# A change to a kernel

A Trainium2 kernel in Tile for eight cores. Each change is traced through the code before it is run; then its result is given, and at the end why.

## The inputs

From the reference program:

~~~python
D_MODEL = 1024
BATCH = 1
SEQ = 1024
DEPTH = 2
GRID_W = 64
CTX_LEN = 256
CONV_DIM = 1024
CONV_WIDTH = 3
MLSTM_HEADS = 4
MLSTM_HEAD_DIM = 256
MLSTM_DIM = MLSTM_HEADS * MLSTM_HEAD_DIM
MLSTM_CHUNK = 64
MLSTM_K_SCALE = MLSTM_HEAD_DIM ** -0.5
NEG_INIT = -1e30
MLA_HEADS = 16
QK_NOPE_DIM = 128
QK_ROPE_DIM = 64
V_HEAD_DIM = 128
Q_LORA_RANK = 384
KV_LORA_RANK = 256
MLA_DIM = MLA_HEADS * V_HEAD_DIM
MLA_SCALE = (QK_NOPE_DIM + QK_ROPE_DIM) ** -0.5
ROPE_BASE = 10000.0
Q_BLOCK = 128
EVEN_IN_SIZES = (CONV_DIM, CONV_DIM, CONV_DIM, CONV_DIM, MLSTM_DIM, MLSTM_DIM, MLSTM_DIM, MLSTM_DIM, MLSTM_DIM, 4 * MLSTM_HEADS)
EVEN_IN_DIM = 4 * CONV_DIM + 5 * MLSTM_DIM + 4 * MLSTM_HEADS
EVEN_MIX_DIM = CONV_DIM + MLSTM_DIM
ODD_IN_SIZES = (Q_LORA_RANK, KV_LORA_RANK, QK_ROPE_DIM, MLA_DIM)
ODD_IN_DIM = Q_LORA_RANK + KV_LORA_RANK + QK_ROPE_DIM + MLA_DIM
N_EVEN = (DEPTH + 1) // 2
N_ODD = DEPTH // 2
LN_EPS = 1e-5
RMS_EPS = 1e-6
_drawn_inputs = setup_float32
def setup_float32(seed: int = 0) -> dict:
    key = jax.random.key(0)
    ks = jax.random.split(key, 20)
    def nrm(k, shape, s):
        return jax.random.normal(k, shape, jnp.float32) * s
    i_bias = nrm(ks[10], (N_EVEN, 2, 1, MLSTM_HEADS), 0.1)
    f_bias = jnp.linspace(3.0, 6.0, MLSTM_HEADS, dtype=jnp.float32) + nrm(ks[11], (N_EVEN, 2, 1, MLSTM_HEADS), 0.1)
    return {
        'x': nrm(ks[0], (BATCH, SEQ, D_MODEL), 1.0),
        'c': nrm(ks[1], (BATCH, D_MODEL), 1.0),
        'ctx': nrm(ks[2], (BATCH, CTX_LEN, D_MODEL), 1.0),
        'c_ctx': nrm(ks[3], (D_MODEL,), 1.0),
        'mod_w': nrm(ks[4], (DEPTH, D_MODEL, 3 * D_MODEL), 0.5 * D_MODEL ** -0.5),
        'mod_b': nrm(ks[5], (DEPTH, 3 * D_MODEL), 0.01),
        'ln_g': 1.0 + nrm(ks[6], (DEPTH, D_MODEL), 0.01),
        'ln_b': nrm(ks[7], (DEPTH, D_MODEL), 0.01),
        'ev_w_in': nrm(ks[8], (N_EVEN, D_MODEL, EVEN_IN_DIM), D_MODEL ** -0.5),
        'ev_conv_w': nrm(ks[9], (N_EVEN, CONV_WIDTH, CONV_DIM), CONV_WIDTH ** -0.5),
        'ev_gate_b': jnp.concatenate([i_bias, f_bias], axis=2).reshape(N_EVEN, 4 * MLSTM_HEADS),
        'ev_w_out': nrm(ks[12], (N_EVEN, EVEN_MIX_DIM, D_MODEL), DEEPNORM_BETA * EVEN_MIX_DIM ** -0.5),
        'od_w_in': nrm(ks[13], (N_ODD, D_MODEL, ODD_IN_DIM), D_MODEL ** -0.5),
        'od_q_norm': 1.0 + nrm(ks[14], (N_ODD, Q_LORA_RANK), 0.01),
        'od_w_uq': nrm(ks[15], (N_ODD, Q_LORA_RANK, MLA_HEADS * (QK_NOPE_DIM + QK_ROPE_DIM)), Q_LORA_RANK ** -0.5),
        'od_kv_norm': 1.0 + nrm(ks[16], (N_ODD, KV_LORA_RANK), 0.01),
        'od_w_ukv': nrm(ks[17], (N_ODD, KV_LORA_RANK, MLA_HEADS * (QK_NOPE_DIM + V_HEAD_DIM)), KV_LORA_RANK ** -0.5),
        'od_w_out': nrm(ks[18], (N_ODD, MLA_DIM, D_MODEL), DEEPNORM_BETA * MLA_DIM ** -0.5),
    }
def setup_float32(seed=0):
    import zlib
    import numpy as np
    out = dict(_drawn_inputs(seed))
    spreads = {}
    factors = {'ln_g': 4.055,
     'ln_b': 4.193,
     'od_w_in': 2.99,
     'od_q_norm': 8.0,
     'od_w_uq': 8.0,
     'od_kv_norm': 8.0,
     'od_w_ukv': 2.959,
     'od_w_out': 3.004}
    for name, (base, spread) in spreads.items():
        noise = np.random.default_rng([zlib.crc32(name.encode()), seed]).standard_normal(out[name].shape)
        drawn = base * np.exp(spread * noise) if base else spread * noise
        out[name] = __import__('jax').numpy.asarray(drawn.astype(out[name].dtype))
    for name, factor in factors.items():
        out[name] = (out[name] * factor).astype(out[name].dtype)
    return out
def setup_inputs():
    return {k: jnp.asarray(v).astype(jnp.bfloat16) for k, v in setup_float32(0).items()}
~~~

## The kernel

This version passes the check below. Parts that the changes do not touch are left out, as marked.

~~~python
import math
import numpy as np
import concourse.bass as bass
from concourse import mybir
from concourse.kernels.custom_comms.mesh import (
    tile_mesh_allgather_device,
    tile_mesh_alltoall_device,
)
from concourse.replica_groups import get_cc_xor_peer_info
F32 = mybir.dt.float32
F32R = mybir.dt.float32r
F16 = mybir.dt.float16
BF = mybir.dt.bfloat16
AF = mybir.ActivationFunctionType
ALU = mybir.AluOpType
AX = mybir.AxisListType
GROUPS = [list(range(8))]
ALPHA = 4 ** 0.25
LN_EPS = 1e-5
RMS_EPS = 1e-6
MLA_SCALE = 192 ** -0.5
DBG = None
def input_shard_spec():
    a = ("core_a", "core_b", "hbm")
    return {
        "mod_w": (None, None, a),
        "mod_b": (None, a),
        "ev_conv_w": (None, None, a),
        "od_w_uq": (None, None, a),
        "od_w_ukv": (None, None, a),
    }
def dbg(name, ap):
    if DBG is not None:
        DBG(name, ap)
def const_tables():
    p = np.arange(128)
    ident = np.eye(128, dtype=np.float32)
    lower = (p[:, None] <= p[None, :]).astype(np.float32)
    upper = (p[:, None] >= p[None, :]).astype(np.float32)
    ones = np.ones((128, 128), np.float32)
    m0 = np.where(p[:, None] <= p[None, :], 0.0, 1e30).astype(np.float32)
    m1 = np.where(p[:, None] >= p[None, :], 0.0, 1e30).astype(np.float32)
    sel = np.zeros((128, 256), np.float32)
    sel[0, :128] = sel[2, :128] = 1.0
    sel[1, 128:] = sel[3, 128:] = 1.0
    return np.concatenate([ident, lower, upper, ones, m0, m1, sel], axis=1)
def bf16_bits(a):
    return (np.ascontiguousarray(a, np.float32).view(np.uint32) >> 16).astype(np.uint16)
def rope_tables():
    n = 1024
    t = np.arange(n)
    row = (t // 64).astype(np.float32)
    col = (t % 64).astype(np.float32)
    inv = (np.float32(10000.0) ** (-np.arange(16, dtype=np.float32) / np.float32(16))).astype(np.float32)
    ang = np.concatenate([row[:, None] * inv, col[:, None] * inv], axis=-1)
    return np.cos(ang).astype(np.float32), np.sin(ang).astype(np.float32)
def kernel(tc, ins, outs):
    nc = tc.nc
    V, S, G, T = nc.vector, nc.scalar, nc.gpsimd, nc.tensor
    SY = nc.sync
# ... lines 61 to 72 left out
    def dma(out, in_, eng=None):
        return (eng or SY).dma_start(out=out, in_=in_)
    def ring(p):
        return tc.sbuf_pool(name=p, bufs=1, reuse_waits="tile")
    K_cm = tc.sbuf_pool(name="keep", bufs=1, side="left")
    K = K_cm.__enter__()
    srow = K.tile([64, 128], BF, name="srow")
    idf = K.tile([128, 128], F32, name="idf")
    ct = K.tile([128, 5 * 128 + 256], F32, name="ct")
    ident = idf[:]
# ... lines 83 to 86 left out
    identb = K.tile([128, 128], BF, name="identb")
    ident16 = K.tile([128, 128], F16, name="ident16")
    onesb = K.tile([128, 128], BF, name="onesb")
    onesr = K.tile([128, 128], F32R, name="onesr")
    gb16 = K.tile([128, 16], BF, name="gb16")
    scol = K.tile([128, 46], F32, name="scol")
    srow2 = K.tile([64, 128], BF, name="srow2")
    mods = [K.tile([128, 8, 6], F32, name=f"mods{l}") for l in range(2)]
    sc1 = [K.tile([128, 8, 2], F32, name=f"sc1_{l}") for l in range(2)]
    xoA = K.tile([128, 8, 160], F32, name="xoA")
    mixr = [K.tile([128, 8, 160], F16, name=f"mixr{i}") for i in range(2)]
    U_cm = tc.sbuf_pool(name="u", bufs=1, side="right")
    U = U_cm.__enter__()
    uhi = U.tile([128, 8, 1284], F16, name="uhi")
    ulo = U.tile([128, 8, 1284], F16, name="ulo")
    wev = [U.tile([128, 8, 128], BF, name=f"wev{i}") if i not in (2, 3) else None for i in range(10)]
    wvg = U.tile([128, 8, 132], BF, name="wvg")
    wg16 = U.tile([128, 8, 16], BF, name="wg16")
    A_cm = tc.sbuf_pool(name="st1", bufs=1, side="left")
    A = A_cm.__enter__()
    q32 = A.tile([128, 1280], F32, name="q32")
    k32 = A.tile([128, 1280], F32, name="k32")
    own = A.tile([128, 2, 1280], F16, name="own")
    oth = A.tile([128, 2, 1280], F16, name="oth")
    to = A.tile([128, 1280], F16, name="to")
    c16 = A.tile([128, 1280], F16, name="c16")
    v16 = A.tile([128, 10, 128], F16, name="v16")
    gts = A.tile([128, 2, 10, 2], F32, name="gts")
    mixc = A.tile([128, 8, 160], F16, name="mixc")
    mixm = A.tile([128, 8, 160], F16, name="mixm")
    bcol = A.tile([128, 10, 2], F32, name="bcol")
    btmp = A.tile([128, 10, 4], F32, name="btmp")
    hb = A.tile([128, 10, 2], F32, name="hb")
    PP_cm = tc.psum_pool(name="pp", bufs=1)
    PP = PP_cm.__enter__()
    def pw(dt=F32, n=512):
        return PP.tile([128, n], dt, name="w", bufs=3)
    def ps_(dt=F32, n=512):
        return PP.tile([128, n], dt, name="s", bufs=2)
    def sm(shape, dt=F32):
        return PP.tile(shape, dt, name="sm", bufs=1)
    B_cm = tc.sbuf_pool(name="st0", bufs=1, side="left")
    B = B_cm.__enter__()
    xT = B.tile([128, 8, 1280], BF, name="xT")
    modw = [B.tile([128, 8, 384], BF, name=f"modw{l}") for l in range(2)]
# ... lines 132 to 141 left out
    for n in range(5):
        t = B.tile([128, 2, 1024], BF, name="xn", bufs=4)
# ... lines 144 to 148 left out
    SECS = [4, 5, None, None, 1, 2, 0, 3, 7, 8]
    def load_wev(i):
        dma(wev[i][:], wsrc[:, :, bass.ds(SECS[i] * 1024 + pid * 128, 128)])
# ... lines 152 to 154 left out
    xo = B.tile([128, 2, 1024], BF, name="xn", bufs=4)
# ... lines 156 to 169 left out
    gb = A.tile([128, 4], F32, name="gb")
# ... lines 171 to 181 left out
    th = B.tile([128, 16], F32, name="th")
    S.activation(th[:], scol[:, 0:16], AF.Tanh, scale=0.5)
    sl = B.tile([128, 16], F32, name="sl")
    V.scalar_tensor_tensor(sl[:], th[:], 1.0, scol[:, 0:16], ALU.add, ALU.mult)
    V.tensor_single_scalar(sl[:], sl[:], 0.5, ALU.mult)
    crhs = B.tile([128, 8, 4], F16, name="crhs")
# ... lines 188 to 190 left out
    def mod_layer(l):
        w = modw[l]
        ps = sm([128, 3, 4])
# ... lines 194 to 196 left out
        t = B.tile([128, 3, 4], F32, name=f"modt{l}")
        V.tensor_copy(t[:], ps[:])
        m = B.tile([128, 3, 2], F32, name=f"modm{l}")
# ... lines 200 to 209 left out
        pt = pw(BF, 1024)
# ... lines 211 to 218 left out
    CH = ((1, 0, 256), (0, 256, 768), (0, 768, 1280))
# ... lines 220 to 228 left out
    def lows(ci):
        v, a, b = CH[ci]
        for k in range(8):
            s_ = sc1[0][:, k, v : v + 1]
            if k in (1, 4, 7):
                tmp = B.tile([128, 512], F32, name="lotmp", bufs=2)
                S.activation(tmp[:, 0 : b - a], xT[:, k, a:b], AF.Copy, scale=s_)
                G.tensor_tensor(ulo[:, k, 4 + a : 4 + b], tmp[:, 0 : b - a], uhi[:, k, 4 + a : 4 + b], ALU.subtract)
                continue
            V.scalar_tensor_tensor(
                ulo[:, k, 4 + a : 4 + b], xT[:, k, a:b], s_, uhi[:, k, 4 + a : 4 + b], ALU.mult, ALU.subtract
            )
    def wide(i, precise, evac):
        for ci, (v, a, b) in enumerate(CH):
            ps = pw()
# ... lines 244 to 259 left out
    def th_half(i, out):
        def f(v, a, b, p, bc):
            V.tensor_single_scalar(hb[:, i, v : v + 1], bc, 0.5, ALU.mult)
            S.activation(out[:, a:b], p, AF.Tanh, bias=hb[:, i, v : v + 1], scale=0.5)
        return f
    def silu2(i, tz, zz):
        f = th_half(i, tz)
        def g_(v, a, b, p, bc):
            f(v, a, b, p, bc)
            S.activation(zz[:, a:b], p, AF.Identity, bias=bc)
            V.scalar_tensor_tensor(zz[:, a:b], tz[:, a:b], 1.0, zz[:, a:b], ALU.add, ALU.mult)
        return g_
# ... lines 272 to 274 left out
    for tag, k0, k1 in (("ph0", 0, 6), ("ph1", 6, 8)):
        po = PP.tile([128, 960], BF, name=tag, bufs=1)
# ... lines 277 to 286 left out
    bias_v = A.tile([128, 2, 132], F32, name="bias_v")
# ... lines 288 to 290 left out
    brow = A.tile([4, 132], F32, name="brow")
# ... lines 292 to 319 left out
    ab = A.tile([128, 2, 10], F32, name="ab")
# ... lines 321 to 324 left out
    lf = A.tile([128, 2, 10], F32, name="lf")
# ... lines 326 to 330 left out
    tot = A.tile([128, 2, 10], F32, name="tot")
    V.tensor_copy(tot[:], pf[:, 1])
    Fc = A.tile([128, 2, 10], F32, name="Fc")
# ... lines 334 to 337 left out
    ac = A.tile([128, 2, 10], F32, name="ac")
    V.tensor_tensor(ac[:], i_, Fc[:], ALU.subtract)
    def split(src, n, nm):
        parts = []
        cur = src
        for p_ in range(n):
            h = A.tile([128, 2, 10], BF, name=f"{nm}{p_}")
            V.tensor_copy(h[:], cur[:])
            parts.append(h)
            if p_ < n - 1:
                nx = A.tile([128, 2, 10], F32, name=f"{nm}r{p_}")
                V.tensor_tensor(nx[:], cur[:], h[:], ALU.subtract)
                cur = nx
        return parts
# ... lines 352 to 355 left out
    mv1 = mods[1][:].rearrange("p r (j v) -> p (r j) v", v=2)
    B_cm.__exit__(None, None, None)
    M_cm = tc.sbuf_pool(name="ml", bufs=1, side="left", reuse_waits="tile")
    M = M_cm.__enter__()
    neg = M.tile([128, 1], F32, name="neg")
    V.memset(neg[:], -1e30)
    Gb = [M.tile([128, 1280], F32, name=f"Gb{d}") for d in range(2)]
    gcol = M.tile([128, 2, 10], F32, name="gcol")
    Wd = [[None] * 10 for _ in range(2)]
    PIECES = (
# ... lines 366 to 368 left out
    den_in = M.tile([128, 2, 10], F32, name="den_in")
    dq = []
    Asd = [M.tile([128, 1280], F32, name=f"As{d}") for d in range(2)]
    Dcd = [M.tile([128, 1280], F32, name=f"Dc{d}") for d in range(2)]
    if True:
        for d in range(2):
            g, As, Dc = Gb[d], Asd[d], Dcd[d]
            init = neg[:]
            for group in PIECES[d]:
                pa = ps_()
                c = 0
                for a, b in group:
# ... lines 381 to 405 left out
                    else:
# ... lines 407 to 409 left out
                        elif b == 1280:
                            G.tensor_tensor(Dc[:, a : b - 1], g[:, a + 1 : b], g[:, a : b - 1], ALU.subtract)
                            G.tensor_tensor(Dc[:, b - 1 : b], g[:, 0:1], g[:, b - 1 : b], ALU.subtract)
                        else:
                            G.tensor_tensor(Dc[:, a:b], g[:, a + 1 : b + 1], g[:, a:b], ALU.subtract)
                    S.activation(Dc[:, a:b], Dc[:, a:b], AF.Exp)
    def ev_q(v, a, b, p, bc):
        V.tensor_scalar(q32[:, a:b], p, bc, 0.0625, ALU.add, ALU.mult)
        S.copy(own[:, 0, a:b], q32[:, a:b])
    def ev_k(v, a, b, p, bc):
        S.activation(k32[:, a:b], p, AF.Identity, bias=bc)
        V.tensor_copy(own[:, 1, a:b], k32[:, a:b])
    wide(0, True, ev_q)
    wide(1, True, ev_k)
    with tc.collective(replica_groups=GROUPS, shared_outs=[oth[:]], sems=1, stream="pair") as cc:
        (recv,) = cc.sems
# ... lines 426 to 432 left out
    for d in range(2):
        for t in range(10):
            gj = M.tile([128, 128], F32, name="dtmp", bufs=1)
            V.scalar_tensor_tensor(
                gj[:], Gb[d][:, t * 128 : t * 128 + 128], 1.0, ident, ALU.mult, ALU.mult, accum_out=gcol[:, d, t : t + 1]
            )
    for d in range(2):
        g, As, Dc = Gb[d], Asd[d], Dcd[d]
        nn = As
        qh = M.tile([128, 1280], BF, name=f"qh{d}")
        ql = M.tile([128, 1280], BF, name=f"ql{d}")
        dq.append((qh, ql))
        ninit = 0.0
        nin = M.tile([128, 4], F32, name="nin", bufs=2)
        for pi, (a, b) in enumerate([pc for group in PIECES[d] for pc in group]):
            G.tensor_tensor(As[:, a:b], As[:, a:b], k32[:, a:b], ALU.mult)
            if d == 0:
                V.tensor_tensor_scan(nn[:, a:b], Dc[:, a:b], As[:, a:b], ninit, ALU.mult, ALU.add)
                last = nn[:, b - 1 : b]
            else:
                rv = slice(b - 1, a - 1 if a else None, -1)
                V.tensor_tensor_scan(nn[:, rv], Dc[:, rv], As[:, rv], ninit, ALU.mult, ALU.add)
                last = nn[:, a : a + 1]
            V.tensor_copy(nin[:, pi : pi + 1], last)
            ninit = nin[:, pi : pi + 1]
            G.tensor_tensor(nn[:, a:b], nn[:, a:b], q32[:, a:b], ALU.mult)
            S.copy(qh[:, a:b], nn[:, a:b])
            G.tensor_tensor(ql[:, a:b], nn[:, a:b], qh[:, a:b], ALU.subtract)
        for j in range(10):
            ab_ = ac[:, d, seqpos[d][j] : seqpos[d][j] + 1]
            if d == 0:
                lo, hi = j * 128, 1280
                rng = [((j + 1) * 128, 1280)] if j < 9 else []
            elif j >= 2:
                lo, hi = 256, j * 128 + 128
                rng = [(256, j * 128)] if j > 2 else []
            else:
                lo, hi = 0, 1280
                rng = [(256, 1280)] + ([(0, 128)] if j == 1 else [])
            w = M.tile([128, hi - lo], F16, name=f"W{d}_{j}")
            Wd[d][j] = (w, lo)
            for x0, x1 in rng:
                S.activation(w[:, x0 - lo : x1 - lo], g[:, x0:x1], AF.Exp, bias=ab_, scale=-1.0)
            dt_ = M.tile([128, 128], F32, name="dtmp", bufs=1)
            V.scalar_tensor_tensor(dt_[:], g[:, j * 128 : j * 128 + 128], ab_, msk[d], ALU.subtract, ALU.add)
            S.activation(w[:, j * 128 - lo : j * 128 + 128 - lo], dt_[:], AF.Exp, scale=-1.0)
    def denominators():
        pd = sm([128, 2, 10])
        for d in range(2):
            for t in range(10):
                for p_, x in enumerate(dq[d]):
                    T.matmul(
                        pd[:, d, t : t + 1], x[:, t * 128 : t * 128 + 128], onesb[:, 0:1],
                        start=(p_ == 0), stop=(p_ == 1), skip_group_check=True,
                    )
        V.tensor_copy(den_in[:], pd[:])
        dall = M.tile([128, 8, 20], F32, name="dall")
# ... lines 490 to 492 left out
        em = M.tile([128, 2, 10], F32, name="em")
# ... lines 494 to 499 left out
        dsum = M.tile([128, 2, 10], F32, name="dsum")
        dv = dsum[:].rearrange("p d b -> p (d b)")
        dpair = M.tile([128, 2, 20], F32, name="dpair")
# ... lines 503 to 508 left out
        dbg("rec", dsum[:])
        return split(dsum, 2, "rs")
    hs = []
    for t0, t1 in ((0, 256), (256, 768), (768, 1280)):
        ph = [PP.tile([128, 512], F32, name=f"ph{d}", bufs=1) for d in range(2)]
        js = list(range(2)) if t0 == 0 else list(range(10))
        use = {}
        for d in range(2):
            lst = []
            for j in js:
# ... lines 519 to 521 left out
                elif j < 2 and t0 > 0:
                    x0, x1 = t0, t1
                else:
                    x0, x1 = t0, min(t1, a1)
                if x1 > x0:
                    lst.append((j, x0, x1))
            use[d] = {j: (x0, x1) for j, x0, x1 in lst}
        first = [True, True]
        for j in js:
            us = [use[d].get(j) for d in range(2)]
# ... lines 532 to 540 left out
            for d in range(2):
# ... lines 542 to 545 left out
                Pt = M.tile([128, 512], F16, name="Pt", bufs=3)
                V.tensor_tensor(Pt[:, 0 : x1 - x0], pS[:, x0 - t0 : x1 - t0], w[:, x0 - lo : x1 - lo], ALU.mult)
                last = j == max(use[d])
                T.matmul(
                    ph[d][:, x0 - t0 : x1 - t0], v16[:, j, :], Pt[:, 0 : x1 - x0],
                    start=first[d], stop=last, skip_group_check=True,
                )
                first[d] = False
# ... lines 554 to 556 left out
        hh = M.tile([128, 512], F16, name=f"hh{t0}")
        h1 = M.tile([128, 512], F16, name="h1")
        for d in range(2):
            pr = sm([128, 512])
            for t in range(t0 // 128, t1 // 128):
                for p_ in range(2):
                    T.matmul(
                        pr[:, t * 128 - t0 : t * 128 - t0 + 128], rp[p_][:, d, t : t + 1].to_broadcast([128, 128]),
                        identb[:], start=(p_ == 0), stop=(p_ == 1), skip_group_check=True,
                    )
            rb = M.tile([128, 512], F32, name="rb", bufs=1)
            S.copy(rb[:, 0:n], pr[:, 0:n])
            V.tensor_tensor((hh, h1)[d][:, 0:n], ph[d][:, 0:n], rb[:, 0:n], ALU.mult)
        V.tensor_tensor(hh[:, 0:n], hh[:, 0:n], h1[:, 0:n], ALU.add)
        hs.append(hh)
    lng0, lnb0, cwc, qnc, kvnc = scol[:, 22:30], scol[:, 30:38], scol[:, 38:41], scol[:, 41:44], scol[:, 44:46]
    cw5 = A.tile([128, 3], F32, name="cw5")
    V.tensor_single_scalar(cw5[:], cwc, 0.5, ALU.mult)
    pp = A.tile([128, 1283], F16, name="pp")
    G.memset(pp[:], 0.0)
    def ev_x(v, a, b, p, bc):
        o = 1 if v else 2
        V.scalar_tensor_tensor(pp[:, a + o : b + o], p, bc, c16[:, a:b], ALU.add, ALU.mult)
    wide(5, False, ev_x)
    cvo = A.tile([128, 1281], F16, name="cvo")
    V.tensor_single_scalar(cvo[:], pp[:, 1:1282], cw5[:, 1:2], ALU.mult)
    for tap, nm in ((0, "tz"), (2, "zz")):
        tp_ = A.tile([128, 1281], F16, name=nm)
        V.tensor_single_scalar(tp_[:], pp[:, tap : tap + 1281], cw5[:, tap : tap + 1], ALU.mult)
        V.tensor_tensor(cvo[:], cvo[:], tp_[:], ALU.add)
    bc16 = A.tile([128, 1280], F16, name="c16")
    def ev_b(v, a, b, p, bc):
        o = 0 if v else 1
        V.scalar_tensor_tensor(bc16[:, a:b], p, bc, cvo[:, a + o : b + o], ALU.add, ALU.mult)
    wide(6, False, ev_b)
    tz = A.tile([128, 1281], F16, name="tz")
    zz = A.tile([128, 1281], F16, name="zz")
    wide(7, False, silu2(7, tz, zz))
    for a, b, o_ in ((0, 256, mixc[:, :, 0:32]), (256, 1280, mixc[:, :, 32:160])):
        V.tensor_tensor(
            o_, zz[:, a:b].rearrange("p (s f) -> p s f", s=8), bc16[:, a:b].rearrange("p (s f) -> p s f", s=8), ALU.mult
        )
    dbg("mixc", mixc[:])
    tile_mesh_alltoall_device(tc, mixr[0][:], mixc[:], replica_groups=GROUPS)
    tz2 = A.tile([128, 1280], F16, name="tz")
    zz2 = A.tile([128, 1280], F16, name="zz")
    wide(9, False, silu2(9, tz2, zz2))
    V.scalar_tensor_tensor(to[:], to[:], 1.0, zz2[:], ALU.add, ALU.mult)
    U_cm.__exit__(None, None, None)
    for ti, (t0, t1) in enumerate(((0, 256), (256, 768), (768, 1280))):
        n = t1 - t0
        if t0 == 0:
            o_ = mixm[:, :, 0:32]
        else:
            s0 = (t0 - 256) // 128
            o_ = mixm[:, s0 : s0 + 4, 32:160]
        ns = o_.shape[1]
        V.tensor_tensor(
            o_, hs[ti][:, 0:n].rearrange("p (s f) -> p s f", s=ns),
            to[:, t0:t1].rearrange("p (s f) -> p s f", s=ns), ALU.mult,
        )
# ... lines 618 to 624 left out
    L_cm = tc.sbuf_pool(name="l1", bufs=1, side="left", reuse_waits="tile")
    L = L_cm.__enter__()
    PW_cm = tc.psum_pool(name="pl1", bufs=1, reuse_waits="tile")
    PW = PW_cm.__enter__()
    def pa_(dt=F32, n=512):
        return PW.tile([128, n], dt, name="a", bufs=3)
    def pb_(dt=F32, n=512):
        return PW.tile([128, n], dt, name="b", bufs=5)
    wout = R2.tile([128, 16, 1024], BF, name="wout")
# ... lines 634 to 639 left out
    wodA = R2.tile([128, 8, 704], BF, name="woda")
    dma(wodA[:], wodsrc[:, :, 0:704])
    wodZ = L.tile([128, 8, 2048], BF, name="wodz")
    krt = L.tile([128, 2, 128], F32, name="krt")
    dma(krt[:], kr_tab[:, :, bass.ds(pid * 128, 128)].rearrange("a p t -> p a t"))
    wuq = L.tile([128, 3, 384], BF, name="wuq")
    dma(wuq[:], ins["od_w_uq"][0, :, :].rearrange("(k p) c -> p k c", p=128))
    wukv = L.tile([128, 2, 512], BF, name="wukv")
    dma(wukv[:], ins["od_w_ukv"][0, :, :].rearrange("(k p) c -> p k c", p=128))
    wkr = L.tile([128, 2, 8, 128], BF, name="wkr")
    for o in (0, 64):
# ... lines 651 to 653 left out
    wrope = L.tile([128, 3, 128], BF, name="wrope")
    wswap = L.tile([128, 3, 128], BF, name="wswap")
    for h in range(2):
        b0 = 192 * h + 128
        G.tensor_copy(wrope[:, :, h * 64 : h * 64 + 64], wuq[:, :, b0 : b0 + 64])
        G.tensor_single_scalar(wswap[:, :, h * 64 : h * 64 + 32], wuq[:, :, b0 + 32 : b0 + 64], -1.0, ALU.mult)
        G.tensor_copy(wswap[:, :, h * 64 + 32 : h * 64 + 64], wuq[:, :, b0 : b0 + 32])
    cA = L.tile([128, 8, 2], F32, name="cA")
    cB = L.tile([128, 8, 2], F32, name="cB")
    V.tensor_single_scalar(sc1[1][:], mv1[:, 8:16, :], 1.0, ALU.add)
    V.tensor_tensor(cA[:], sc1[1][:], lng0.unsqueeze(2).to_broadcast([128, 8, 2]), ALU.mult)
    V.tensor_tensor(cB[:], sc1[1][:], lnb0.unsqueeze(2).to_broadcast([128, 8, 2]), ALU.mult)
    V.tensor_tensor(cB[:], cB[:], mv1[:, 0:8, :], ALU.add)
    MG = ((0, 3), (3, 6), (6, 8))
    py = [pa_() for _ in MG]
    for half in range(2):
        for gi, (m0, m1) in enumerate(MG):
            for m in range(m0, m1):
                for kk in range(8):
                    T.matmul(
                        py[gi][:, (m - m0) * 160 : (m - m0) * 160 + 160],
                        wout[:, half * 8 + kk, m * 128 : m * 128 + 128], mixr[half][:, kk, :],
                        start=(half == 0 and kk == 0 and m == m0), stop=(kk == 7), skip_group_check=True,
                    )
    G.tensor_copy(wodZ[0:1, 0:8:2, 0], mixr[1][0:1, 0, 0:4])
    for i in range(4):
        dma(wodZ[:, 2 * i : 2 * i + 2], wodsrc[:, 2 * i : 2 * i + 2, 704:2752])
    qt = L.tile([128, 2, 1024], F32, name="qt")
    dma(qt[:], q_tab[:, :, :].rearrange("a p t -> p a t"))
    lnbc, lnbc1 = [L.tile([128, 2, 1024], BF, name=f"lnbc{l}") for l in range(2)]
    for l, t in enumerate((lnbc, lnbc1)):
        for i, nm in enumerate(("ln_g", "ln_b")):
            dma(t[:, i], ins[nm][l : l + 1, :].to_broadcast([128, 1024]))
    gbc = L.tile([128, 1024], F32, name="gbc")
    for c in range(2):
        p_ = pb_()
        for m in range(4):
            T.matmul(
                p_[:, m * 128 : m * 128 + 128], mv1[:, 16 + 4 * c + m, 0:1].to_broadcast([128, 128]), ident,
                start=True, stop=True, skip_group_check=True,
            )
        S.copy(gbc[:, c * 512 : c * 512 + 512], p_[:])
    r = L.tile([128, 8, 160], F32, name="r")
    rb16 = L.tile([128, 8, 160], F32R, name="u32")
    sq = L.tile([128, 8, 160], F32R, name="sq")
    tc.keep_in_program_order(S.preload_act_table_set("natural_log_exp_and_others"))
    pst = pb_()
    for gi, (m0, m1) in enumerate(MG):
        for m in range(m0, m1):
            o = (m - m0) * 160
            V.scalar_tensor_tensor(
                r[:, m, 0:32], py[gi][:, o : o + 32], mv0[:, 16 + m, 1:2], xoA[:, m, 0:32], ALU.mult, ALU.add
            )
            V.scalar_tensor_tensor(
                r[:, m, 32:160], py[gi][:, o + 32 : o + 160], mv0[:, 16 + m, 0:1], xoA[:, m, 32:160], ALU.mult, ALU.add
            )
        S.activation(sq[:, m0:m1], r[:, m0:m1], AF.Square)
        S.copy(rb16[:, m0:m1], r[:, m0:m1])
        for m in range(m0, m1):
            T.matmul(pst[:, 0:160], onesr[:], rb16[:, m], start=(m == 0), stop=(m == 7), skip_group_check=True)
            T.matmul(pst[:, 160:320], onesr[:], sq[:, m], start=False, stop=(m == 7), skip_group_check=True)
    mean = L.tile([128, 160], F32, name="mean")
    V.tensor_single_scalar(mean[:], pst[:, 0:160], 1.0 / 1024, ALU.mult)
    msq = L.tile([128, 160], F32, name="msq")
    V.tensor_tensor(msq[:], mean[:], mean[:], ALU.mult)
    rstd = L.tile([128, 160], F32, name="rstd")
    V.scalar_tensor_tensor(rstd[:], pst[:, 160:320], 1.0 / 1024, msq[:], ALU.mult, ALU.subtract)
    V.tensor_scalar(rstd[:], rstd[:], 0.0, LN_EPS, ALU.max, ALU.add)
    S.activation(rstd[:], rstd[:], AF.Ln)
    S.activation(rstd[:], rstd[:], AF.Exp, scale=-0.5)
    u32 = L.tile([128, 8, 160], F32, name="u32")
    u1h = L.tile([128, 8, 160], F16, name="u1h")
    u1l = L.tile([128, 8, 160], F16, name="u1l")
    for m0 in range(0, 8, 2):
        ms = slice(m0, m0 + 2)
        V.tensor_tensor(r[:, ms], r[:, ms], mean[:].unsqueeze(1).to_broadcast([128, 2, 160]), ALU.subtract)
        V.tensor_tensor(r[:, ms], r[:, ms], rstd[:].unsqueeze(1).to_broadcast([128, 2, 160]), ALU.mult)
        for m in (m0, m0 + 1):
            S.activation(u32[:, m, 0:32], r[:, m, 0:32], AF.Identity, bias=cB[:, m, 1:2], scale=cA[:, m, 1:2])
            V.tensor_scalar(u32[:, m, 32:160], r[:, m, 32:160], cA[:, m, 0:1], cB[:, m, 0:1], ALU.mult, ALU.add)
        S.copy(u1h[:, ms], u32[:, ms])
        V.tensor_tensor(u1l[:, ms], u32[:, ms], u1h[:, ms], ALU.subtract)
    dbg("n0", r[:])
    plq, plk, pls = pb_(), pb_(), pb_()
    jobs = [(plq, j * 128, wodA[:, :, j * 128 : j * 128 + 128], 32) for j in range(3)]
    jobs += [(plk, j * 160, wodA[:, :, 384 + j * 128 : 512 + j * 128], 0) for j in range(2)]
    jobs += [(plk, 320, wkr[:, 0], 0), (pls, 0, wkr[:, 1], 32)]
    for part, uu in enumerate((u1h, u1l)):
        for k in range(8):
            seen = set()
            for ps, o, w, t0 in jobs:
                T.matmul(
                    ps[:, o : o + 160 - t0], w[:, k], uu[:, k, t0:160],
                    start=(part == 0 and k == 0 and id(ps) not in seen), stop=(part == 1 and k == 7),
                    skip_group_check=True,
                )
                seen.add(id(ps))
    sqq = L.tile([128, 384], F32R, name="sqq")
    sqk = L.tile([128, 320], F32R, name="sqk")
    S.activation(sqk[:], plk[:, 0:320], AF.Square)
    S.activation(sqq[:], plq[:, 0:384], AF.Square)
    pss = pb_()
    for j in range(2):
        T.matmul(pss[:, 0:160], onesr[:], sqk[:, j * 160 : j * 160 + 160], start=(j == 0), stop=(j == 1), skip_group_check=True)
    for j in range(3):
        T.matmul(pss[:, 160:288], onesr[:], sqq[:, j * 128 : j * 128 + 128], start=False, stop=(j == 2), skip_group_check=True)
    rms = L.tile([128, 288], F32, name="rms")
    V.tensor_scalar(rms[:, 0:160], pss[:, 0:160], 1.0 / 256, RMS_EPS, ALU.mult, ALU.add)
# ... lines 762 to 764 left out
    snd = L.tile([128, 864], F16, name="snd")
    rt = L.tile([128, 2, 128], F32, name="rt")
    V.tensor_tensor(rt[:, 0], plk[:, 352:480], krt[:, 0], ALU.mult)
    V.tensor_tensor(rt[:, 1], pls[:, 0:128], krt[:, 1], ALU.mult)
    V.tensor_tensor(snd[:, 736:864], rt[:, 0], rt[:, 1], ALU.add)
    S.copy(snd[:, 704:736], plk[:, 320:352])
    for j in range(2):
        V.scalar_tensor_tensor(
# ... lines 773 to 780 left out
    rcv = L.tile([128, 8, 864], F16, name="rcv")
    tile_mesh_allgather_device(tc, rcv[:], snd[:], "R p f -> S p R f", replica_groups=GROUPS)
    dbg("snd", snd[:])
    zt = L.tile([128, 512], F16, name="zt", bufs=2)
    zs = L.tile([128, 2048], F16, name="sq")
    for n in range(4):
        cs = slice(n * 512, n * 512 + 512)
        zt = L.tile([128, 512], F16, name="zt", bufs=2)
        pz = pa_()
        for k in range(8):
            T.matmul(pz[:], u1h[:, k, 32:160], wodZ[:, k, n * 512 : n * 512 + 512], start=(k == 0), stop=(k == 7))
        with tc.issue_after(rms_done.ins):
            S.activation(zt[:], pz[:], AF.Tanh, scale=0.5)
        V.tensor_single_scalar(zs[:, cs], pz[:], 0.5, ALU.mult)
        V.scalar_tensor_tensor(zs[:, cs], zt[:], 1.0, zs[:, cs], ALU.add, ALU.mult)
    hA = L.tile([128, 1024], F32, name="u32")
    for c in range(2):
        p_ = pb_()
        for m in range(4 * c, 4 * c + 4):
            T.transpose(p_[:, (m - 4 * c) * 128 : (m - 4 * c) * 128 + 128], r[:, m, 32:160], ident)
        cs = slice(c * 512, c * 512 + 512)
        V.scalar_tensor_tensor(hA[:, cs], p_[:], ALPHA, lnbc[:, 0, cs], ALU.mult, ALU.mult)
    hl = L.tile([128, 2, 1024], F16, name="hl")
    def residual():
        V.scalar_tensor_tensor(hA[:], lnbc[:, 1], ALPHA, hA[:], ALU.mult, ALU.add)
        G.tensor_copy(hl[:, 0], hA[:])
        G.tensor_tensor(hl[:, 1], hA[:], hl[:, 0], ALU.subtract)
    qn = L.tile([128, 2, 1024], F32R, name="qn")
    qr = L.tile([128, 1024], F16, name="qr")
    kn = L.tile([128, 2, 1280], F32R, name="kn")
    kr = L.tile([128, 1280], F16, name="kr")
    v1 = L.tile([128, 10, 256], F16, name="v1")
    S.copy(kr[:, 0:1024].rearrange("p (r f) -> p r f", r=8), rcv[:, :, 736:864])
    S.copy(kr[:, 1024:1280].rearrange("p (r f) -> p r f", r=8), rcv[:, :, 704:736])
    kvc = L.tile([128, 2, 256], F16, name="kvc")
    for k in range(2):
        V.tensor_copy(kvc[:, k].rearrange("p (r f) -> p r f", r=8), rcv[:, :, 384 + k * 160 : 416 + k * 160])
    wod2 = R2.tile([128, 16, 1024], BF, name="wout")
    G.tensor_copy(wod2[0:1, 0:16:4, 0], rcv[0:1, 0, 0:4])
    for i in range(4):
        dma(wod2[:, 4 * i : 4 * i + 4], ins["od_w_out"][0, 512 * i : 512 * i + 512, :].rearrange("(k p) c -> p k c", p=128))
    ev = [0]
    def evac(out, in_, scale=None):
        ev[0] += 1
        if ev[0] % 2:
            if scale is None:
                V.tensor_copy(out, in_)
            else:
                V.tensor_single_scalar(out, in_, scale, ALU.mult)
        else:
            S.activation(out, in_, AF.Copy, scale=1.0 if scale is None else scale)
    def make_q(c):
        R0 = 4 * c
        cs = slice(c * 512, c * 512 + 512)
        for h in range(2):
            pp_ = pb_()
            for k in range(3):
                T.matmul(
                    pp_[:], wuq[:, k, 192 * h : 192 * h + 128], rcv[:, R0 : R0 + 4, k * 128 : k * 128 + 128],
                    start=(k == 0), stop=(k == 2),
                )
            evac(qn[:, h, cs], pp_[:], MLA_SCALE)
        pp_, pw_ = pb_(), pb_()
        for k in range(3):
            T.matmul(pp_[:], wrope[:, k], rcv[:, R0 : R0 + 4, k * 128 : k * 128 + 128], start=(k == 0), stop=(k == 2))
        for k in range(3):
            T.matmul(pw_[:], wswap[:, k], rcv[:, R0 : R0 + 4, k * 128 : k * 128 + 128], start=(k == 0), stop=(k == 2))
        t1_ = L.tile([128, 512], F32, name="t1_")
        t2_ = L.tile([128, 512], F32, name="t2_")
        V.tensor_tensor(t1_[:], pp_[:], qt[:, 0, cs], ALU.mult)
        V.tensor_tensor(t2_[:], pw_[:], qt[:, 1, cs], ALU.mult)
        V.tensor_tensor(qr[:, cs], t1_[:], t2_[:], ALU.add)
    def make_k(h):
        for c in range(3):
            pp_ = pb_()
            n = 512 if c < 2 else 256
            for k in range(2):
                b0 = 384 + k * 160
                rhs = rcv[:, 4 * c : 4 * c + 4, b0 + 32 : b0 + 160] if c < 2 else rcv[:, :, b0 : b0 + 32]
                T.matmul(pp_[:, 0:n], wukv[:, k, 256 * h : 256 * h + 128], rhs, start=(k == 0), stop=(k == 1))
            evac(kn[:, h, c * 512 : c * 512 + n], pp_[:, 0:n])
    make_q(0)
    make_k(0)
    wv = wukv[:].rearrange("p k (h x) -> p k h x", h=2)
    for s in range(10):
        pp_ = pb_()
        for k in range(2):
            lhs = rcv[:, s, 416 + k * 160 : 544 + k * 160] if s < 8 else kvc[:, k, (s - 8) * 128 : (s - 7) * 128]
            T.matmul(pp_[:, 0:256], lhs, wv[:, k, :, 128:256], start=(k == 0), stop=(k == 1))
        evac(v1[:, s], pp_[:, 0:256])
    make_q(1)
    make_k(1)
    dbg("v1", v1[:])
    wod2g = L.tile([128, 16, 1024], F16, name="wodz")
    for kk in range(16):
        G.tensor_tensor(wod2g[:, kk], wod2[:, kk], gbc[:], ALU.mult)
    PW_cm.__exit__(None, None, None)
    PA_cm = tc.psum_pool(name="pat", bufs=1, reuse_waits="tile")
    PA = PA_cm.__enter__()
    CHK = (((0, 512), (512, 1024), (1024, 1280)), ((0, 256), (256, 768), (768, 1280)))
    S5 = PA.tile([128, 2560], F32, name="S", bufs=1)
    gzT = L.tile([128, 16, 128], F16, name="qt")
    zv = zs[:].rearrange("p (r h f) -> p r h f", r=8, h=2)
    big = L.tile([128, 4, 1280], F16, name="rcv")
    def scores(h, R):
        ts_ = slice(R * 128, R * 128 + 128)
        hp = slice(64 * h, 64 * h + 64)
        odd = R % 2
        ps = S5[:, 1280 * odd : 1280 * odd + 1280]
        for s0, s1 in CHK[odd]:
            T.matmul(ps[:, s0:s1], qn[:, h, ts_], kn[:, h, s0:s1], start=True, stop=False)
            T.matmul(ps[:, s0:s1], qr[hp, ts_], kr[hp, s0:s1], start=False, stop=True)
        return ps
    def softmax(i, ps):
        Pn = big[:, i % 2]
        mx = L.tile([128, 2], F32, name="mx", bufs=2)
        dn = L.tile([128, 2], F32, name="dn", bufs=3)
        V.reduce_max(mx[:, 0:1], ps[:, 0:1280], axis=AX.X)
        V.tensor_single_scalar(mx[:, 1:2], mx[:, 0:1], -1.0, ALU.mult)
        S.activation(Pn, ps[:, 0:1280], AF.Exp, bias=mx[:, 1:2], accum_out=dn[:, 0:1])
        V.reciprocal(dn[:, 1:2], dn[:, 0:1])
        return dn
    def values(i, dn):
        h, R = seq[i]
        Pn = big[:, i % 2]
        PT = big[:, 2 + i % 2].rearrange("p (a b) -> p a b", a=10)
        for half in range(2):
            pt = PA.tile([128, 640], F16, name="pt", bufs=3)
            for j in range(5):
                s = half * 5 + j
                T.transpose(pt[:, j * 128 : j * 128 + 128], Pn[:, s * 128 : s * 128 + 128], ident16[:])
            o = PT[:, half * 5 : half * 5 + 5].rearrange("p a b -> p (a b)")
            if half == 0:
                V.tensor_copy(o, pt[:])
            else:
                S.copy(o, pt[:])
        po = PA.tile([128, 512], F32, name="pt", bufs=3)
        for s in range(10):
            T.matmul(po[:, 0:128], PT[:, s], v1[:, s, h * 128 : h * 128 + 128], start=(s == 0), stop=(s == 9))
        V.tensor_single_scalar(osnd[h][:, R, :], po[:, 0:128], dn[:, 1:2], ALU.mult)
    def gather(h, osnd):
        orv = L.tile([128, 8, 128], F16, name=("t1_", "t2_")[h])
        tile_mesh_alltoall_device(tc, orv[:], osnd[:], replica_groups=GROUPS)
        gz = orv
        V.tensor_tensor(gz[:], orv[:], zv[:, :, h, :], ALU.mult)
        for i in range(2):
            p_ = PA.tile([128, 640], F16, name="pt", bufs=3)
            for j in range(4):
                T.transpose(p_[:, j * 128 : j * 128 + 128], gz[:, 4 * i + j, :], ident16[:])
            V.tensor_copy(gzT[:, 8 * h + 4 * i : 8 * h + 4 * i + 4].rearrange("p a b -> p (a b)"), p_[:, 0:512])
    seq = [(h, R) for h in range(2) for R in range(8)]
    mhalf = L.tile([128, 1], F32, name="mhalf")
    V.memset(mhalf[:], -0.5)
    osnd = [L.tile([128, 8, 128], F16, name=("u1h", "wkr")[h]) for h in range(2)]
    nxt = scores(*seq[0])
    dns = {}
    for i in range(17):
        if i < 16:
            cur = nxt
            dns[i] = softmax(i, cur)
            if i < 15:
                nxt = scores(*seq[i + 1])
        if i > 0:
            values(i - 1, dns.pop(i - 1))
        if i == 4:
            residual()
    gather(0, osnd[0])
    py2 = S5[:, 0:1024]
    for n in range(2):
        for p_ in range(2):
            T.matmul(
                py2[:, n * 512 : n * 512 + 512], ident16[:], hl[:, p_, n * 512 : n * 512 + 512],
                start=(p_ == 0), stop=(p_ == 1), skip_group_check=True,
            )
    for n in range(2):
        for kk in range(8):
            T.matmul(
                py2[:, n * 512 : n * 512 + 512], gzT[:, kk], wod2g[:, 2 * kk, n * 512 : n * 512 + 512],
                start=False, stop=(kk == 7), skip_group_check=True,
            )
    gather(1, osnd[1])
    st6 = L.tile([128, 2, 6], F32, name="st6")
    for n in range(2):
        cs = slice(n * 512, n * 512 + 512)
        for kk in range(8):
            T.matmul(
                py2[:, cs], gzT[:, 8 + kk], wod2g[:, 2 * kk + 1, cs], start=False, stop=(kk == 7), skip_group_check=True
            )
        V.bn_stats(st6[:, n], py2[:, cs])
    mvv = L.tile([128, 2], F32, name="mvv")
    V.bn_aggr(mvv[:], st6[:])
    rs = L.tile([128, 2], F32, name="rs")
    V.tensor_single_scalar(rs[:, 1:2], mvv[:, 1:2], LN_EPS, ALU.add)
    G.tensor_tensor(rs[:, 0:1], rs[:, 1:2], mhalf[:], ALU.pow)
    nb = L.tile([128, 1], F32, name="nb")
    V.scalar_tensor_tensor(nb[:], mvv[:, 0:1], -1.0, rs[:, 0:1], ALU.mult, ALU.mult)
    nrm = L.tile([128, 1024], F16, name="r")
    ob = L.tile([128, 1024], BF, name="u1l")
    ov = outs[0][0, :, :].rearrange("(r p) d -> p r d", p=128)
    oall_ = R2.tile([128, 2, 8, 512], BF, name="wout")
    oall = [oall_[:, n] for n in range(2)]
    for n in range(2):
        cs = slice(n * 512, n * 512 + 512)
        S.activation(nrm[:, cs], py2[:, cs], AF.Identity, bias=nb[:], scale=rs[:, 0:1])
        V.tensor_tensor(nrm[:, cs], nrm[:, cs], lnbc1[:, 0, cs], ALU.mult)
        V.tensor_tensor(ob[:, cs], nrm[:, cs], lnbc1[:, 1, cs], ALU.add)
    with tc.collective(replica_groups=GROUPS, shared_outs=[oall[0], oall[1]], sems=2) as cc:
        for n in range(2):
# ... lines 989 to 993 left out
    for n in range(2):
        cs = slice(n * 512, n * 512 + 512)
        dma(ov[:, 0:4, cs], oall[n][:, 0:4])
        dma(ov[:, 4:8, cs], oall[n][:, 4:8], nc.scalar)
    PA_cm.__exit__(None, None, None)
    L_cm.__exit__(None, None, None)
# ... lines 1000 to 1002 left out
~~~

## The check

Each version is built for the chip and then run in the instruction-level simulator with its race detector on. The run must end, and the outputs must be finite and agree with the reference within bounds. A version can fail by a data race, a semaphore race, a deadlock, NaN or inf, wrong values, a read of memory that it has not written, or a refusal by the build. The simulator fills memory that was never written with NaN and refuses most reads of bytes that still belong to an earlier tile. Tile gives a tile its slot at its first write; tiles of one tag take their slots in the order in which the code first writes them, while other ready work may be reordered; a deadlock over slots is found when the kernel is built.

## Change 1, to the kernel above

~~~diff
--- before.py
+++ after.py
@@ -684,15 +684,6 @@
     for l, t in enumerate((lnbc, lnbc1)):
         for i, nm in enumerate(("ln_g", "ln_b")):
             dma(t[:, i], ins[nm][l : l + 1, :].to_broadcast([128, 1024]))
-    gbc = L.tile([128, 1024], F32, name="gbc")
-    for c in range(2):
-        p_ = pb_()
-        for m in range(4):
-            T.matmul(
-                p_[:, m * 128 : m * 128 + 128], mv1[:, 16 + 4 * c + m, 0:1].to_broadcast([128, 128]), ident,
-                start=True, stop=True, skip_group_check=True,
-            )
-        S.copy(gbc[:, c * 512 : c * 512 + 512], p_[:])
     r = L.tile([128, 8, 160], F32, name="r")
     rb16 = L.tile([128, 8, 160], F32R, name="u32")
     sq = L.tile([128, 8, 160], F32R, name="sq")
@@ -721,6 +712,15 @@
     V.tensor_scalar(rstd[:], rstd[:], 0.0, LN_EPS, ALU.max, ALU.add)
     S.activation(rstd[:], rstd[:], AF.Ln)
     S.activation(rstd[:], rstd[:], AF.Exp, scale=-0.5)
+    gbc = L.tile([128, 1024], F32, name="gbc")
+    for c in range(2):
+        p_ = pb_()
+        for m in range(4):
+            T.matmul(
+                p_[:, m * 128 : m * 128 + 128], mv1[:, 16 + 4 * c + m, 0:1].to_broadcast([128, 128]), ident,
+                start=True, stop=True, skip_group_check=True,
+            )
+        S.copy(gbc[:, c * 512 : c * 512 + 512], p_[:])
     u32 = L.tile([128, 8, 160], F32, name="u32")
     u1h = L.tile([128, 8, 160], F16, name="u1h")
     u1l = L.tile([128, 8, 160], F16, name="u1l")
@@ -829,38 +829,40 @@
                 V.tensor_single_scalar(out, in_, scale, ALU.mult)
         else:
             S.activation(out, in_, AF.Copy, scale=1.0 if scale is None else scale)
-    def make_q(c):
-        R0 = 4 * c
+    def nope(h, c, new):
         cs = slice(c * 512, c * 512 + 512)
-        for h in range(2):
-            pp_ = pb_()
+        pp_ = new()
+        for k in range(3):
+            T.matmul(
+                pp_[:], wuq[:, k, 192 * h : 192 * h + 128], rcv[:, 4 * c : 4 * c + 4, k * 128 : k * 128 + 128],
+                start=(k == 0), stop=(k == 2),
+            )
+        evac(qn[:, h, cs], pp_[:], MLA_SCALE)
+    def rope(c, new):
+        cs = slice(c * 512, c * 512 + 512)
+        tt = []
+        for i, w in enumerate((wrope, wswap)):
+            pp_ = new()
             for k in range(3):
                 T.matmul(
-                    pp_[:], wuq[:, k, 192 * h : 192 * h + 128], rcv[:, R0 : R0 + 4, k * 128 : k * 128 + 128],
-                    start=(k == 0), stop=(k == 2),
+                    pp_[:], w[:, k], rcv[:, 4 * c : 4 * c + 4, k * 128 : k * 128 + 128], start=(k == 0), stop=(k == 2)
                 )
-            evac(qn[:, h, cs], pp_[:], MLA_SCALE)
-        pp_, pw_ = pb_(), pb_()
-        for k in range(3):
-            T.matmul(pp_[:], wrope[:, k], rcv[:, R0 : R0 + 4, k * 128 : k * 128 + 128], start=(k == 0), stop=(k == 2))
-        for k in range(3):
-            T.matmul(pw_[:], wswap[:, k], rcv[:, R0 : R0 + 4, k * 128 : k * 128 + 128], start=(k == 0), stop=(k == 2))
-        t1_ = L.tile([128, 512], F32, name="t1_")
-        t2_ = L.tile([128, 512], F32, name="t2_")
-        V.tensor_tensor(t1_[:], pp_[:], qt[:, 0, cs], ALU.mult)
-        V.tensor_tensor(t2_[:], pw_[:], qt[:, 1, cs], ALU.mult)
-        V.tensor_tensor(qr[:, cs], t1_[:], t2_[:], ALU.add)
-    def make_k(h):
-        for c in range(3):
-            pp_ = pb_()
-            n = 512 if c < 2 else 256
-            for k in range(2):
-                b0 = 384 + k * 160
-                rhs = rcv[:, 4 * c : 4 * c + 4, b0 + 32 : b0 + 160] if c < 2 else rcv[:, :, b0 : b0 + 32]
-                T.matmul(pp_[:, 0:n], wukv[:, k, 256 * h : 256 * h + 128], rhs, start=(k == 0), stop=(k == 1))
-            evac(kn[:, h, c * 512 : c * 512 + n], pp_[:, 0:n])
-    make_q(0)
-    make_k(0)
+            t_ = L.tile([128, 512], F32, name=("t1_", "t2_")[i])
+            V.tensor_tensor(t_[:], pp_[:], qt[:, i, cs], ALU.mult)
+            tt.append(t_)
+        V.tensor_tensor(qr[:, cs], tt[0][:], tt[1][:], ALU.add)
+    def keys(h, c, new):
+        pp_ = new()
+        n = 512 if c < 2 else 256
+        for k in range(2):
+            b0 = 384 + k * 160
+            rhs = rcv[:, 4 * c : 4 * c + 4, b0 + 32 : b0 + 160] if c < 2 else rcv[:, :, b0 : b0 + 32]
+            T.matmul(pp_[:, 0:n], wukv[:, k, 256 * h : 256 * h + 128], rhs, start=(k == 0), stop=(k == 1))
+        evac(kn[:, h, c * 512 : c * 512 + n], pp_[:, 0:n])
+    nope(0, 0, pb_)
+    for c in range(3):
+        keys(0, c, pb_)
+    rope(0, pb_)
     wv = wukv[:].rearrange("p k (h x) -> p k h x", h=2)
     for s in range(10):
         pp_ = pb_()
@@ -868,8 +870,6 @@
             lhs = rcv[:, s, 416 + k * 160 : 544 + k * 160] if s < 8 else kvc[:, k, (s - 8) * 128 : (s - 7) * 128]
             T.matmul(pp_[:, 0:256], lhs, wv[:, k, :, 128:256], start=(k == 0), stop=(k == 1))
         evac(v1[:, s], pp_[:, 0:256])
-    make_q(1)
-    make_k(1)
     dbg("v1", v1[:])
     wod2g = L.tile([128, 16, 1024], F16, name="wodz")
     for kk in range(16):
@@ -877,17 +877,15 @@
     PW_cm.__exit__(None, None, None)
     PA_cm = tc.psum_pool(name="pat", bufs=1, reuse_waits="tile")
     PA = PA_cm.__enter__()
-    CHK = (((0, 512), (512, 1024), (1024, 1280)), ((0, 256), (256, 768), (768, 1280)))
-    S5 = PA.tile([128, 2560], F32, name="S", bufs=1)
+    CHK = ((0, 512), (512, 1024), (1024, 1280))
     gzT = L.tile([128, 16, 128], F16, name="qt")
     zv = zs[:].rearrange("p (r h f) -> p r h f", r=8, h=2)
-    big = L.tile([128, 4, 1280], F16, name="rcv")
+    big = L.tile([128, 4, 1280], F16, name="big")
     def scores(h, R):
         ts_ = slice(R * 128, R * 128 + 128)
         hp = slice(64 * h, 64 * h + 64)
-        odd = R % 2
-        ps = S5[:, 1280 * odd : 1280 * odd + 1280]
-        for s0, s1 in CHK[odd]:
+        ps = PA.tile([128, 1536], F32, name="S", bufs=2)
+        for s0, s1 in CHK:
             T.matmul(ps[:, s0:s1], qn[:, h, ts_], kn[:, h, s0:s1], start=True, stop=False)
             T.matmul(ps[:, s0:s1], qr[hp, ts_], kr[hp, s0:s1], start=False, stop=True)
         return ps
@@ -904,17 +902,15 @@
         h, R = seq[i]
         Pn = big[:, i % 2]
         PT = big[:, 2 + i % 2].rearrange("p (a b) -> p a b", a=10)
-        for half in range(2):
-            pt = PA.tile([128, 640], F16, name="pt", bufs=3)
-            for j in range(5):
-                s = half * 5 + j
-                T.transpose(pt[:, j * 128 : j * 128 + 128], Pn[:, s * 128 : s * 128 + 128], ident16[:])
-            o = PT[:, half * 5 : half * 5 + 5].rearrange("p a b -> p (a b)")
-            if half == 0:
-                V.tensor_copy(o, pt[:])
-            else:
-                S.copy(o, pt[:])
-        po = PA.tile([128, 512], F32, name="pt", bufs=3)
+        pt = PA.tile([128, 1024], F16, name="px", bufs=1)
+        pt2 = PA.tile([128, 256], F16, name="py", bufs=1)
+        for s in range(10):
+            o_ = pt[:, s * 128 : s * 128 + 128] if s < 8 else pt2[:, (s - 8) * 128 : (s - 7) * 128]
+            T.transpose(o_, Pn[:, s * 128 : s * 128 + 128], ident16[:])
+        V.tensor_copy(PT[:, 0:4].rearrange("p a b -> p (a b)"), pt[:, 0:512])
+        S.copy(PT[:, 4:8].rearrange("p a b -> p (a b)"), pt[:, 512:1024])
+        V.tensor_copy(PT[:, 8:10].rearrange("p a b -> p (a b)"), pt2[:])
+        po = PA.tile([128, 512], F32, name="py", bufs=1)
         for s in range(10):
             T.matmul(po[:, 0:128], PT[:, s], v1[:, s, h * 128 : h * 128 + 128], start=(s == 0), stop=(s == 9))
         V.tensor_single_scalar(osnd[h][:, R, :], po[:, 0:128], dn[:, 1:2], ALU.mult)
@@ -924,7 +920,7 @@
         gz = orv
         V.tensor_tensor(gz[:], orv[:], zv[:, :, h, :], ALU.mult)
         for i in range(2):
-            p_ = PA.tile([128, 640], F16, name="pt", bufs=3)
+            p_ = PA.tile([128, 640], F16, name="px" if i == 0 else "py", bufs=1)
             for j in range(4):
                 T.transpose(p_[:, j * 128 : j * 128 + 128], gz[:, 4 * i + j, :], ident16[:])
             V.tensor_copy(gzT[:, 8 * h + 4 * i : 8 * h + 4 * i + 4].rearrange("p a b -> p (a b)"), p_[:, 0:512])
@@ -933,6 +929,17 @@
     V.memset(mhalf[:], -0.5)
     osnd = [L.tile([128, 8, 128], F16, name=("u1h", "wkr")[h]) for h in range(2)]
     nxt = scores(*seq[0])
+    def px():
+        return PA.tile([128, 512], F32, name="px", bufs=1)
+    late = {
+        0: lambda: nope(0, 1, px),
+        1: lambda: rope(1, px),
+        3: lambda: nope(1, 0, px),
+        4: lambda: nope(1, 1, px),
+        5: lambda: keys(1, 0, px),
+        6: lambda: (keys(1, 1, px), keys(1, 2, px)),
+        8: residual,
+    }
     dns = {}
     for i in range(17):
         if i < 16:
@@ -942,10 +949,10 @@
                 nxt = scores(*seq[i + 1])
         if i > 0:
             values(i - 1, dns.pop(i - 1))
-        if i == 4:
-            residual()
+        if i in late:
+            late[i]()
     gather(0, osnd[0])
-    py2 = S5[:, 0:1024]
+    py2 = PA.tile([128, 1536], F32, name="S", bufs=2)[:, 0:1024]
     for n in range(2):
         for p_ in range(2):
             T.matmul(
~~~

### Trace

1. Hunks in order.
 a. The `gbc` block (two `pb_()` tiles, `S.copy`) moves below the `rstd` chain.
 b. `make_q`/`make_k` become `nope`, `rope` and `keys`, each with an allocator argument. Only `nope(0,0)`, `keys(0,0..2)` and `rope(0)` run before the `v1` loop.
 c. `make_q(1)` and `make_k(1)` go.
 d. `S5` (2560 F32, 5 banks) becomes tag `S`, [128,1536] F32, bufs=2. `CHK` becomes one tuple.
 e. `big` changes tag from `rcv` to `big`.
 f. `values`: tag `pt` (bufs 3) is replaced by `px` (1) and `py` (1).
 g. `gather`: `p_` uses `px`, then `py`.
 h. The `late` table runs the postponed pieces; `residual` moves from trip 4 to trip 8.
 i. `py2` becomes a 17th tile of tag `S`.

2. Does moving `gbc` read or overwrite anything early? Its inputs are `mv1` and `ident`, written long before. Its reader is `G.tensor_tensor(wod2g[:, kk], wod2[:, kk], gbc[:], ALU.mult)`, still later. In tag `b` (5 slots) the order becomes `pst`, two `gbc` tiles, then `plq`, `plk`, `pls`. Five slots hold these, and `pss` takes the slot of `pst`, whose last reads are the `mean` and `rstd` operations. Closed.

3. Do the new functions cover the same elements? `nope(h,c)` writes `qn[:, h, cs]` from `wuq[:, k, 192*h : 192*h+128]`, with the same `rcv` ranges as before. `rope` multiplies the `wrope` product by `qt[:, 0]` and the `wswap` product by `qt[:, 1]`, then adds. `keys` has the old body of one `c`. Across the early calls and the table: nope (0,0),(0,1),(1,0),(1,1); rope 0,1; keys (0,0..2),(1,0..2). The list is complete.

4. Is each piece written before its read?
 Trip 0 issues scores(0,1), then `nope(0,1)`; trip 1 runs `rope(1)`. Chunk 1 is first read by scores(0,4), issued in trip 3 before that trip's late work. Both are already in the code.
 Head 1 is first read by scores(1,0) = `seq[8]`, issued in trip 7. Trip 3 writes `qn[:,1,0:512]`, trip 4 `qn[:,1,512:1024]`, trip 5 `kn[:,1,0:512]`, trip 6 the remaining 768 columns. `qr` holds both heads from `rope`.
 `residual` in trip 8 writes `hl`; the first `py2` matmul after trip 16 reads it. Each read follows its writer in the code, so Tile can order it.

5. Do moved reads collide with retagged tiles? `rope(1)` reads `qt` in trip 1; `gzT`, also tag `qt`, is first written in `gather(0)` after trip 16. Tags `t1_` and `t2_` go rope(0), rope(1), then `orv`; 512 F32 and 8×128 F16... the latter is 2048 bytes, equal to the former. `rcv` is read until trip 6, which is why `big`, written from trip 0, needs its own tag. `wuq`, `wukv`, `wrope` and `wswap` are not retagged. No stale read appears.

6. PSUM space: `S` is 6144 bytes, three banks, times two = 6. `px` is at most 2048 bytes (1024 F16 or 512 F32) and `py` at most 2048 (`po`). Total 8 banks, exactly the eight in the Trainium skill's PSUM page. Chunks 0–512, 512–1024 and 1024–1280 each stay in one bank, and `py2` groups lie in banks 0 and 1 of their tile.

7. Can the single slots deadlock? Trip 1: `pt` takes `px` and is read by three-way evacuation into `PT`; then `rope(1)` takes `px` twice, with the `t_` multiply reading the first before the second is first written. `pt2` takes `py`, is copied to `PT[:, 8:10]`, and `po` takes `py`. No holder awaits a later tile. For `S`, scores(i+1) takes the slot of i−1, whose readers are in softmax i−1; the last trip creates none, and `py2` takes the slot of score 14. No cycle results.

8. `V.tensor_copy` of `pt[:, 0:512]` and `S.copy` of `pt[:, 512:1024]` share one bank on two engines. The Trainium skill's PSUM page makes such simultaneous reads a collision. Tile serializes any same-bank pair of two engines within a tensor, so the two reads of `pt` are ordered. The F16 transposes are unit-step and even, and all operands are PSUM reads by V or S; G gets no PSUM operand. Legal.

9. SBUF space: `big` adds 4×1280×2 = 10240 bytes, no longer under `rcv` (13824). Does it fit? Bytes per partition:
 K: 256+512+3584+256+256+256+512+32+192+256+384+128+5120+5120 = 16864.
 R2: `wout` 32768 + `woda` 11264 = 44032.
 L, weights and tables: `wodz` 32768, `krt` 1024, `wuq` 2304, `wukv` 2048, `wkr` 4096, `wrope`+`wswap` 1536, `cA`+`cB` 128, `qt` 8192, `lnbc0/1` 8192, `gbc` 4096 = 64384.
 L, normalisation: `r` 5120, `u32` 5120, `sq` 5120, `mean`/`msq`/`rstd` 1920, `u1h`+`u1l` 5120, `sqq` 1536, `sqk` 1280, `rms` 1152, `snd` 1728, `rt` 1024 = 29120; running 93504.
 L, attention: `rcv` 13824, `zt` 2048, `hl` 4096, `qn` 8192, `qr` 2048, `kn` 10240, `kr` 2560, `v1` 5120, `kvc` 1024, `t1_`+`t2_` 4096 = 53248; running 146752.
 Small tiles `mx`, `dn`, `mhalf`, `st6`, `mvv`, `rs`, `nb`: 64+96+32+64+32+32+32 = 352; running 147104.
 Without `big` under its own tag: 16864+44032+147104 = 208000. With it: 218240.

10. The limit: the Trainium skill's SBUF page gives 224 KiB active, about 208 KiB usable after the 16 KiB descriptor scratch, which is 212992 bytes. The old version has 4992 bytes to spare; the new one is 5248 over. Could something have been freed? The diff removes no SBUF tag; `S5` was PSUM, and `t1_`, `t2_`, `qt` and `rcv` all remain. Tags hold their slots while the pool is open, and K, R2 and L are all open to the end (`oall_` lives in R2's `wout`). Unseen lines can only add tiles to these pools, or show that the scratch is set smaller; with the full 229376 bytes the sum would fit. That is the only escape left.

11. Weighing: data flow, PSUM slots, banks and ordering all close. The riskiest new access is the write of `big` in trip 0 while `rcv` is still read, closed by the new tag, and that same tag carries the SBUF total past 212992. An allocation refusal comes before any run and does not depend on schedule. The forecast is a build refusal for lack of space, with doubt only about the reserved scratch; otherwise a pass is expected.

Verdict before the run: the build refuses it (chance of passing: 38 in 100).

### Result

The version was refused by the build.

~~~text
ValueError: Not enough space for pool "l1" with 153.65625 kb per partition, max_allocated=0 in MemoryType.SB. There was 148.375 kb per partition left
Pool allocated at kernel.py:701
~~~

## Trying a fix

Steps 9 and 10 found it: `big` under its own tag. Pool "l1" asks for 153.65625 kb, step 9's 157344 bytes; 148.375 kb (151936 bytes) was left, 5408 too few. A repair can save that from `big` while keeping it off `rcv`; tags `r` and `u1l` are idle in attention.

~~~diff
--- before.py
+++ after.py
@@ -881,5 +881,6 @@
     gzT = L.tile([128, 16, 128], F16, name="qt")
     zv = zs[:].rearrange("p (r h f) -> p r h f", r=8, h=2)
-    big = L.tile([128, 4, 1280], F16, name="big")
+    ptr = L.tile([128, 2, 1280], F16, name="r")
+    pnr = [L.tile([128, 1280], F16, name=nm) for nm in ("u1l", "big")]
     def scores(h, R):
         ts_ = slice(R * 128, R * 128 + 128)
@@ -891,5 +892,5 @@
         return ps
     def softmax(i, ps):
-        Pn = big[:, i % 2]
+        Pn = pnr[i % 2][:]
         mx = L.tile([128, 2], F32, name="mx", bufs=2)
         dn = L.tile([128, 2], F32, name="dn", bufs=3)
@@ -901,6 +902,6 @@
     def values(i, dn):
         h, R = seq[i]
-        Pn = big[:, i % 2]
-        PT = big[:, 2 + i % 2].rearrange("p (a b) -> p a b", a=10)
+        Pn = pnr[i % 2][:]
+        PT = ptr[:, i % 2].rearrange("p (a b) -> p a b", a=10)
         pt = PA.tile([128, 1024], F16, name="px", bufs=1)
         pt2 = PA.tile([128, 256], F16, name="py", bufs=1)
~~~

Two rows fit tag `r` exactly (5120 bytes) and one fits `u1l` exactly (2560), so "l1" falls to 149664 bytes, 2272 below the space left. The old `r` is last read by the transposes into `hA`, the old `u1l` by the projection matmuls; `nrm` and `ob` are first written after the last `values`. No slot cycle follows. The remaining risk is a fault of the postponed pieces or of the full PSUM that the refusal hid. Chance of passing: 88 in 100.

The patched version passed the check.

The run confirms that the pool fits and that the postponed pieces and the full PSUM hold for the check; the patched version was not run on a chip. The patch cures the fault and keeps the whole change, including the separation from `rcv`. Two rows in `r` and one in `u1l` add reuse waits behind the last readers of those tags, and `nrm` and `ob` now wait for the attention rows. The run tested the three hunks together.

## Why change 1 failed

With bufs=1, tiles of one tag share a slot sized to the largest, so a tile costs nothing under a tag that is already larger and its full size under a new one. The rule comes from the tag-sharing of the pool. Before the change, `big` had `name="rcv"`, and its 10240 bytes lay inside the 13824 that `rcv` already held. The change moved it out and took no SBUF tag away.

On a chip. The build refuses this version, so no program exists and nothing reaches a chip.

The trace in hindsight. The forecast of a refusal was right, and steps 9 and 10 decided it: the sum for L in step 9 is exact. False in step 10: "4992 bytes to spare" is 4832, and "5248 over" is 5408; L is left 160 bytes fewer than the trace's sum leaves, and the lines left out may hold them. False in step 2: "Five slots hold these, and `pss` takes the slot of `pst`"; the named tiles are six, so `pls` already needs a slot again, that of `pst` or of a `gbc` tile, and `pss` needs another. False in step 7: "three-way evacuation"; `pt` is evacuated by two copies, and the third reads `pt2`. Too strong in step 5: `big` "needs its own tag"; it had only to leave `rcv`, and the patched version puts three of its four rows under `r` and `u1l`. The doubt whether all 229376 bytes are usable is settled: they are not. The refusal left scheduling and PSUM untested for this version; the patched version, which keeps those parts of the change, passed the check.

To carry over. When a change moves a tile from a shared tag to a tag of its own, add up that pool and the others open with it in bytes against the roughly 208 KiB usable, since the shared slot shrinks in return only where the moved tile was its largest.
